# A change to a kernel

A Trainium2 kernel in Tile. Each change is traced through the code before it is run; then its result is given, and at the end why.

## The inputs

From the reference program:

~~~python
D_MODEL = 1024
BATCH = 1
SEQ = 512
DEPTH = 1
CHUNK = 64
Q_BLOCK = 128
SB_HEADS = 8
SB_HEAD_DIM = 64
SB_WIDTH = SB_HEADS * SB_HEAD_DIM
HG_HEADS = 4
HG_HEAD_DIM = 128
HG_WIDTH = HG_HEADS * HG_HEAD_DIM
N_BRANCH = 2
D_FF = 4 * D_MODEL
IN_COLS = 3 * SB_WIDTH + 4 * HG_WIDTH + N_BRANCH * D_MODEL
EPS = 1e-6
DEPTH_2 = 2
GRID_W = 64
CTX_LEN = 256
N_MIXERS = 2
N_A = (DEPTH_2 + 1) // 2
N_B = DEPTH_2 // 2
MLA_HEADS = 8
QK_NOPE = 128
QK_ROPE = 64
V_DIM = 128
QK_DIM = QK_NOPE + QK_ROPE
Q_LORA = 384
KV_LORA = 256
ROPE_THETA = 10000.0
GM_CHUNK = 128
GM_GROUPS = 8
GM_HALF = 2 * D_MODEL
GM_GROUP_DIM = GM_HALF // GM_GROUPS
FFN_HIDDEN = 4 * D_MODEL
N_MOD = 6
_drawn_inputs = setup_inputs
def setup_inputs(seed=0):
    out = dict(first_inputs(seed))
    for name, value in second_inputs(seed + 1).items():
        if name != "x":
            out[name + "_2"] = value
    return out
def setup_inputs(seed=0):
    import zlib
    import numpy as np
    out = dict(_drawn_inputs(seed))
    spreads = {}
    factors = {'b_gate': 6.064,
     'lb_logits': 2.766,
     'hg_norm_g': 3.349,
     'ctx_2': 4.913,
     'norm_mix_g_2': 3.259,
     'mla_q_a_norm_2': 8.0,
     'mla_kv_a_norm_2': 8.0,
     'mla_q_norm_2': 8.0,
     'mla_k_norm_2': 8.0,
     'gm_ln_g_2': 5.454,
     'gm_ln_b_2': 24.207,
     'gm_bs_2': 5.698,
     'norm_ffn_g_2': 4.561}
    for name, (base, spread) in spreads.items():
        noise = np.random.default_rng([zlib.crc32(name.encode()), seed]).standard_normal(out[name].shape)
        drawn = base * np.exp(spread * noise) if base else spread * noise
        out[name] = __import__('jax').numpy.asarray(drawn.astype(out[name].dtype))
    for name, factor in factors.items():
        out[name] = (out[name] * factor).astype(out[name].dtype)
    return out
~~~

## The kernel

This version passes the check below. Parts that the changes do not touch are left out, as marked.

~~~python
from contextlib import ExitStack, contextmanager
import numpy as np
import concourse.bass as bass
import concourse.tile as tile
from concourse import mybir
F32 = mybir.dt.float32
F32R = mybir.dt.float32r
BF16 = mybir.dt.bfloat16
U32 = mybir.dt.uint32
I32 = mybir.dt.int32
AF = mybir.ActivationFunctionType
ALU = mybir.AluOpType
AX = mybir.AxisListType
PSUM = bass.MemoryType.PSUM
T = 512
TC = 256
EPS = 1e-6
ORDER = ("S0", "H0", "S1", "S2", "H1", "S3", "H2", "G0", "H3", "G1")
LEVELS = (64, 32, 16, 8, 4, 2, 1)
COLS = (
    ("g1", 8), ("bg", 16), ("lba", 4), ("lbb", 4), ("hgg", 4), ("g2", 8), ("gf", 8),
    ("ab0", 48), ("ab1", 48), ("nm0", 8), ("nm1", 8), ("nf0", 8), ("nf1", 8),
    ("qan", 3), ("kvan", 2), ("qnn", 1), ("qnp", 1), ("knn", 1), ("knp", 1), ("lng", 16), ("lnb", 16),
)
COL = {}
_at = 0
for _n, _w in COLS:
    COL[_n] = _at
    _at += _w
NCOL = _at
class Kernel:
    def __init__(self, ctx, tc, aps, tap=None):
        self.ctx, self.tc, self.nc, self.a = ctx, tc, tc.nc, aps
        self.tap = tap or (lambda *x: None)
    def S(self, n=T, dt=F32, name="t"):
        return self.sp.tile([128, n], dt, tag="s", name=name)
    def F(self, n=T, dt=F32, name="f", tag="f"):
        return self.fp.tile([128, n], dt, tag=tag, name=name, bufs=self.tags.get(tag))
    def P(self, name="ps"):
        return self.pp.tile([128, 512], F32, tag="ps", name=name)
    def O(self, name="po"):
        return self.pp.tile([128, 512], F32, tag="po", name=name)
    def Q(self, name="pq", tag="pq"):
        return self.pq.tile([128, 512], F32, tag=tag, name=name, bufs=self.banks[tag])
    @contextmanager
    def phase(self, name, banks, **tags):
        tc = self.tc
        with tc.tile_pool(name=f"f{name}", bufs=1, reuse_waits="tile") as self.fp, ExitStack() as es:
            self.tags, self.banks = tags, banks
            self.pq = es.enter_context(tc.tile_pool(name=f"q{name}", bufs=1, space=PSUM, reuse_waits="tile"))
            yield
    def col(self, name, i=0):
        c = COL[name] + i
        return self.cols[:, c:c + 1]
    def tt(self, out, a, b, op, eng=None):
        (eng or self.nc.vector).tensor_tensor(out=out, in0=a, in1=b, op=op)
    def stt(self, out, a, s, b, op0, op1, eng=None):
        (eng or self.nc.vector).scalar_tensor_tensor(out=out, in0=a, scalar=s, in1=b, op0=op0, op1=op1)
    def act(self, out, x, func, scale=1.0, bias=0.0, **k):
        self.nc.scalar.activation(out=out, in_=x, func=func, scale=scale, bias=bias, **k)
    def split_into(self, hi, lo, x, gain=None):
        nc = self.nc
        if gain is None:
            nc.scalar.copy(hi, x)
            self.tt(lo, x, hi.bitcast(F32), ALU.subtract)
        else:
            self.act(hi, x, AF.Copy, scale=gain)
            self.stt(lo, x, gain, hi.bitcast(F32), ALU.mult, ALU.subtract)
    def split(self, x, gain=None, n=T, tag=None):
        if tag is None:
            hi, lo = self.S(n, F32R, "hi"), self.S(n, F32R, "lo")
        else:
            hi, lo = self.F(n, F32R, "hi", tag), self.F(n, F32R, "lo", tag)
        self.split_into(hi, lo, x, gain)
        return hi, lo
    def wload(self, src):
        n = src.shape[-1]
        raw = self.wp.tile([128, 1024], F32, tag="wr", name="wr")[:, :n]
        self.last_load = self.nc.sync.dma_start(raw, src)
        hi = self.wp.tile([128, 1024], F32R, tag="wh", name="wh")[:, :n]
        lo = self.wp.tile([128, 1024], F32R, tag="wl", name="wl")[:, :n]
        self.split_into(hi, lo, raw)
        return hi, lo
    def wsplit(self, w, k, c=128):
        hi, lo = w
        return [(hi[:, i * c:(i + 1) * c], lo[:, i * c:(i + 1) * c]) for i in range(k)]
    def mm3(self, out, ls, rs, start=True, stop=True):
        n = len(ls)
        for i, ((lh, ll), (rh, rl)) in enumerate(zip(ls, rs)):
            self.nc.tensor.matmul(out, lh, rh, start=start and i == 0, stop=False)
            self.nc.tensor.matmul(out, lh, rl, start=False, stop=False)
            self.nc.tensor.matmul(out, ll, rh, start=False, stop=stop and i == n - 1)
    def mm(self, out, l, r, start=True, stop=True):
        self.nc.tensor.matmul(out, l, r, start=start, stop=stop)
    def recip(self, out, x):
        self.nc.vector.reciprocal(out=out, in_=x)
    class Sum:
        def __init__(self, k, n=T):
            self.k, self.n, self.acc = k, n, None
        def add(self, x, gain=1.0):
            k = self.k
            sq = k.S(self.n, name="sq")
            k.act(sq, x, AF.Square, scale=gain)
            if self.acc is None:
                self.acc = sq
            else:
                k.tt(self.acc, self.acc, sq, ALU.add)
    def small(self, n=8, dt=F32, name="c"):
        return self.cp.tile([128, 16], dt, tag="c", name=name)[:, :n]
    def sums(self, acc, n=T, bank=None):
        ps = (bank or self.P)()
        for t in range(n // 128):
            self.mm(ps[:, 2 * t:2 * t + 2], acc[:, 128 * t:128 * t + 128], self.ones[:, 0:2])
        return ps[:, :n // 64]
    def rsqrt(self, out, x, d):
        v = self.nc.vector
        a = self.small(16, name="ra")[:, :x.shape[1]]
        b = self.small(16, name="rb")[:, :x.shape[1]]
        v.tensor_scalar(out=a, in0=x, scalar1=1.0 / d, scalar2=EPS, op0=ALU.mult, op1=ALU.add)
        v.tensor_scalar(out=out.bitcast(I32), in0=a.bitcast(I32), scalar1=-0.5, scalar2=1597463007.0, op0=ALU.mult,
                        op1=ALU.add)
        for _ in range(3):
            self.tt(b, out, out, ALU.mult)
            self.stt(b, b, -0.5, a, ALU.mult, ALU.mult)
            self.stt(out, b, 1.5, out, ALU.add, ALU.mult)
    def spread(self, c, n=T, bank=None):
        k = n // 128
        d = self.S(n, name="diag")
        self.tt(d.rearrange("p (k c) -> p k c", c=128), self.ident[:, None, :].to_broadcast([128, k, 128]),
                c.rearrange("p (k two) -> p k two", two=2)[:, :, 0:1].to_broadcast([128, k, 128]), ALU.mult)
        ps = (bank or self.P)()
        self.mm(ps[:, :n], self.ones, d)
        return ps[:, :n]
    def rstd(self, acc, d, n=T, bank=None):
        c = self.small()[:, :n // 64]
        self.rsqrt(c, self.sums(acc, n, bank), d)
        return self.spread(c, n, bank)
    def mod_gain(self, norm, m, which):
        o = self.kp.tile([128, 8], F32, tag=f"mg{self.uid}", name="mg")
        self.uid += 1
        sc = m[:, 8 * which:8 * which + 8]
        c = COL[norm]
        self.stt(o, sc, 1.0, self.cols[:, c:c + 8], ALU.add, ALU.mult)
        return o
    def modulated(self, xs, r, gains, shifts, n=T, tags=None):
        out = []
        for k in range(8):
            t = self.S(n, name="mod")
            self.stt(t, xs[k], gains[:, k:k + 1], r, ALU.mult, ALU.mult)
            hi, lo = ((self.S(n, F32R, "hl") if tags is None else self.F(n, F32R, "hl", tags[(2 * k + i) % len(tags)]))
                      for i in range(2))
            self.act(hi, t, AF.Identity, bias=shifts[:, k:k + 1])
            self.stt(lo, t, shifts[:, k:k + 1], hi.bitcast(F32), ALU.add, ALU.subtract)
            out.append((hi, lo))
        return out
    def ada_begin(self):
        nc, a = self.nc, self.a
        self.sc = []
        for i in range(2):
            t = self.F(1024, F32, "silu", "silu")
            nc.sync.dma_start(t, a["cc"][i:i + 1, :].to_broadcast([128, 1024]))
            for j in range(2):
                v = t[:, j * 512:(j + 1) * 512]
                s = self.S(name="sg")
                self.act(s, v, AF.Sigmoid)
                self.tt(v, v, s, ALU.mult)
            self.sc.append(t)
    def ada(self, layer, lo, hi):
        nc = self.nc
        for n in range(lo, hi):
            w = self.wp.tile([128, 1024], F32, tag="wr", name="ada")
            nc.sync.dma_start(w, self.a["ada"][layer, n])
            outs = [(self.m[layer], self.sc[0])]
            if layer == 0 and n < 16:
                outs.append((self.m[2], self.sc[1]))
            for m, s in outs:
                d = self.F(1024, BF16, "adaj", "adaj")
                nc.vector.scalar_tensor_tensor(out=d, in0=w, scalar=1.0, in1=s, op0=ALU.mult, op1=ALU.mult,
                                               accum_out=m[:, n:n + 1])
        c = COL[f"ab{layer}"]
        for m in ([self.m[0]] if layer == 0 else [self.m[1]]):
            self.tt(m[:, lo:hi], m[:, lo:hi], self.cols[:, c + lo:c + hi], ALU.add)
        if layer == 0 and lo < 16:
            h = min(hi, 16)
            self.tt(self.m[2][:, lo:h], self.m[2][:, lo:h], self.cols[:, c + lo:c + h], ALU.add)
    def mlp(self, w1, w2, xs, add, scale=None, extra=None, final=None):
        step = [0]
        def ff1(g):
            r = []
            for j in range(8):
                w = self.wload(w1[g * 8 + j])
                ps = self.O() if j % 2 else self.P()
                self.mm3(ps, self.wsplit(w, 8), xs)
                t = self.F(name="relu", tag="relu")
                if scale is None:
                    self.nc.vector.tensor_scalar(out=t, in0=ps, scalar1=0.0, scalar2=None, op0=ALU.max)
                else:
                    self.stt(t, ps, 0.0, scale(), ALU.max, ALU.mult)
                self.act(t, t, AF.Square)
                r.append(self.split(t, tag="f"))
                if extra:
                    extra(step[0])
                    step[0] += 1
            return r
        def ff2(g, acts):
            for m in range(8):
                w = self.wload(w2[g * 8 + m])
                ps = self.Q()
                self.mm3(ps, self.wsplit(w, 8), acts)
                add(m, ps, g == 3)
                if extra:
                    extra(step[0])
                    step[0] += 1
        acts = ff1(0)
        for g in range(4):
            nx = ff1(g + 1) if g < 3 else None
            ff2(g, acts)
            acts = nx
    def run(self):
        nc, tc, ctx, a = self.nc, self.tc, self.ctx, self.a
        self.uid = 0
        self.kp = kp = ctx.enter_context(tc.tile_pool(name="const", bufs=1))
        self.wp = ctx.enter_context(tc.tile_pool(name="w", bufs=3))
        self.sp = ctx.enter_context(tc.tile_pool(name="s", bufs=30))
        self.cp = ctx.enter_context(tc.tile_pool(name="c", bufs=12))
        self.dp = ctx.enter_context(tc.tile_pool(name="d", bufs=1, space=bass.MemoryType.DRAM))
        self.pp = ctx.enter_context(tc.tile_pool(name="ps", bufs=2, space=PSUM))
        self.cols = kp.tile([128, NCOL], F32, tag="cols", name="cols")
        nc.sync.dma_start(self.cols, a["cols"])
        self.ones = kp.tile([128, 128], F32, tag="ones", name="ones")
        nc.vector.memset(self.ones, 1.0)
        self.eps = kp.tile([128, 1], F32, tag="eps", name="eps")
        nc.vector.memset(self.eps, EPS)
        self.ident = kp.tile([128, 128], F32, tag="ident", name="ident")
        nc.sync.dma_start(self.ident, a["ident"])
        self.m = m0, m1, mc = [kp.tile([128, 48], F32, tag=f"m{i}", name="m") for i in range(3)]
        with self.phase("a", dict(wT=3, o=1), xs=16, qv=8, sb=7, hg=16, hm=3, gate=4, lb=1):
            self.mixer_one()
        with self.phase("b", dict(pq=4), f=34, relu=3, silu=2, adaj=2):
            self.mlp_one()
        with self.phase("c", dict(pl=2, pc=1, o=1), cs=2, ckv0=4, ckv1=4, v=16, qz=4, qn=5, k0=8, k1=6, kp0=4, kp1=2, pt=4,
                        pr=4, sm=4, rq=2):
            self.mla(m0, mc)
        with self.phase("d", dict(pq=4), f=34, relu=3, silu=2, adaj=2):
            self.mla_out(m0)
            self.tap("x2", self.x)
            self.modulated_mlp(0, m0)
        self.tap("x3", self.x)
        with self.phase("e", dict(pq=4), f=38, big=3, st=4, mv=4, rv=4, b=2):
            self.gmlp(m1)
        self.tap("x4", self.x)
        with self.phase("f", dict(pq=4), f=40, relu=4):
            self.modulated_mlp(1, m1)
    def mlp_one(self):
        nc, a, h = self.nc, self.a, self.x
        xs = [self.split(h[m], self.col("g2", m)) for m in range(8)]
        self.tap("h", h)
        ssq, r2 = self.ss, []
        def scale():
            if not r2:
                r = self.S(name="rstd")
                nc.scalar.copy(r, self.rstd(ssq.acc, 1024))
                r2.append(r)
            return r2[0]
        self.ada_begin()
        s1, s2 = self.Sum(self), self.Sum(self)
        def add(m, ps, last):
            self.tt(h[m], h[m], ps, ALU.add)
            if last:
                s1.add(h[m])
                s2.add(h[m], self.col("gf", m))
        def extra(i):
            if 4 <= i < 52:
                self.ada(0, i - 4, i - 3)
        self.mlp(a["ff1"], a["ff2"], xs, add, scale, extra)
        self.tap("h2", h)
        c1, c2 = self.small(), self.small()
        p2 = self.sums(s2.acc)
        self.rsqrt(c1, self.sums(s1.acc), 1024)
        self.tt(c2, c1, p2, ALU.mult)
        self.tt(c2, c2, c1, ALU.mult)
        c3 = self.small()
        self.rsqrt(c3, c2, 1024)
        self.tt(c3, c3, c1, ALU.mult)
        self.h, self.c1, self.c2 = h, c1, c3
    def mixer_one(self):
        nc, tc, a = self.nc, self.tc, self.a
        xs, ssq = [], self.Sum(self)
        for k in range(8):
            x = self.S(name="x")
            nc.sync.dma_start(x, a["xT"][k])
            xs.append(self.split(x, self.col("g1", k), tag="xs"))
            ssq.add(x)
        state = {}
        def norm():
            if not state:
                state["r"] = self.S(name="rstd")
                nc.scalar.copy(state["r"], self.rstd(ssq.acc, 1024))
            return state["r"]
        def feat(m, name="u", tag="f"):
            w = self.wload(a["w_in"][m])
            ps = self.P()
            self.mm3(ps, self.wsplit(w, 8), xs)
            t = self.F(name=name, tag=tag)
            self.tt(t, ps, norm(), ALU.mult)
            return t
        qz = [self.F(T, F32R, "qz", "qv") for _ in range(4)]
        vz = [self.F(T, F32R, "vz", "qv") for _ in range(4)]
        for i in range(4):
            nc.gpsimd.memset((qz[i][64:128] if i < 2 else qz[i][0:64]).bitcast(F32), 0.0)
            o = 64 if i < 2 else 0
            nc.gpsimd.memset(vz[i].rearrange("p (t c) -> p t c", c=128)[:, :, o:o + 64].bitcast(F32), 0.0)
        osb, ohg, part, merged = [], [], [], []
        self.hgrn_begin()
        def gated(b, m, o, w, tag):
            t = feat(28 + 8 * b + m, "gate", tag)
            self.act(t, t, AF.Sigmoid, bias=self.col("bg", 8 * b + m))
            ps = self.Q("pg", "wT")
            self.mm3(ps, self.wsplit(self.wload(a[w][m]), 4), o)
            self.tt(t, t, ps, ALU.mult)
            return t
# ... lines 322 to 338 left out
        self.x, self.ss = [], self.Sum(self)
# ... lines 340 to 408 left out
        small = self.F(16, name="small", tag="lb")
# ... lines 410 to 421 left out
    def hgrn(self, h, f, iv, q, g):
# ... lines 423 to 430 left out
        self.act(k, f, AF.Sigmoid, scale=-1.0)
# ... lines 432 to 441 left out
        f2 = self.S(name="f2")
# ... lines 443 to 474 left out
        for l in range(8):
            ps = self.O("sc")
            if l < 7:
                w = LEVELS[l]
                x = self.F(name="x", tag="hg")
                B = lambda y: y.rearrange("p (c t) -> p c t", t=2 * w)
                ref = B(b)[:, :, w - 1:w].to_broadcast([128, T // (2 * w), w])
                self.tt(B(x)[:, :, 0:w], ref, B(b)[:, :, 0:w], ALU.subtract, nc.gpsimd)
                self.tt(B(x)[:, :, w:], B(b)[:, :, w:], ref, ALU.subtract, nc.gpsimd)
                self.act(x, x, AF.Exp)
                self.tt(B(x)[:, :, 0:w], B(x)[:, :, 0:w], B(k)[:, :, 0:w], ALU.mult)
                self.tt(B(x)[:, :, w:], B(x)[:, :, w:], B(q)[:, :, w:], ALU.mult)
                ls = rs = x
            else:
                ls, rs = k, q
            for j in range(4):
                c = slice(128 * j, 128 * j + 128)
                self.mm(ps[:, c], ls[:, c], rs[:, c])
            nc.vector.copy_predicated(C3(sT), masks[l], C3(ps))
        o = self.O("o")
        for j in range(4):
            c = slice(128 * j, 128 * j + 128)
            self.mm(o[:, c], v[j], sT[:, c], stop=j == 0)
            if j:
                self.mm(o[:, c], st[:, 128 * j - 128:128 * j], qe[:, c], start=False)
        self.tap(f"ohr{h}", [o])
        ss = self.Sum(self)
        ss.add(o)
        oo = self.S(name="oo")
        self.act(oo, o, AF.Copy, scale=self.col("hgg", h))
        self.tt(oo, oo, self.rstd(ss.acc, 128, bank=self.O), ALU.mult)
        self.tt(oo, oo, g, ALU.mult)
        self.tap(f"ohg{h}", [oo])
        return oo
    def residual(self, m, ps, gate):
        self.stt(self.x[m], ps, gate, self.x[m], ALU.mult, ALU.add)
    def modulated_mlp(self, layer, m):
        nc, a = self.nc, self.a
        r = self.rstd(self.ss.acc, 1024)
        xs = self.modulated(self.x, r, self.mod_gain(f"nf{layer}", m, 4), m[:, 24:32])
        self.ss = self.Sum(self)
        if layer == 0:
            self.ada_begin()
        def add(i, ps, last):
            self.residual(i, ps, m[:, 40 + i:41 + i])
            if last:
                if layer == 0:
                    self.ss.add(self.x[i])
                else:
                    nc.sync.dma_start(a["out"][i], self.x[i])
        def extra(i):
            if layer == 0 and 4 <= i < 52:
                self.ada(1, i - 4, i - 3)
        self.mlp(a["f1"][layer], a["f2"][layer], xs, add, None, extra)
    def mla(self, m, mc):
        nc, a = self.nc, self.a
        gs = self.mod_gain("nm0", m, 1)
        gh = self.kp.tile([128, 8], F32, tag="gh", name="gh")
        self.tt(gh, gs, self.cols[:, COL["gf"]:COL["gf"] + 8], ALU.mult)
        r = self.spread(self.c2)
        xs = self.modulated(self.h, r, gh, m[:, 0:8], tags=["pt"] * 4 + ["k0"] * 8 + ["kp0"] * 4)
        r = self.spread(self.c1)
        self.saved = self.dp.tile([8, 128, T], F32, tag="saved", name="saved")
        for k in range(8):
            self.stt(self.h[k], self.h[k], self.col("gf", k), r, ALU.mult, ALU.mult)
            nc.sync.dma_start(self.saved[k], self.h[k])
        self.tap("y1", self.h)
# ... lines 542 to 545 left out
        sel = self.kp.tile([128, 8], F32, tag="sel", name="sel")
        nc.sync.dma_start(sel, a["sel"])
        swap = [(i + 16) % 32 for i in range(32)]
        def rope(x):
            s = self.S(name="rot")
            nc.vector.stream_shuffle(s, x, swap)
            self.tt(s, s, sin, ALU.mult, nc.gpsimd)
            self.tt(x, x, cos, ALU.mult)
            self.tt(x, x, s, ALU.add)
        cq, ss = [], self.Sum(self)
        for i in range(3):
            w = self.wload(a["wq_a"][i])
            ps = self.P()
            self.mm3(ps, self.wsplit(w, 8), xs)
            ss.add(ps)
            cq.append(self.split(ps, self.col("qan", i)))
        rcq = self.kp.tile([128, 8], F32, tag="rcq", name="rcq")
        self.rsqrt(rcq, self.sums(ss.acc), 384)
        rb = rcq.rearrange("p (t two) -> p t two", two=2)[:, :, 0:1].to_broadcast([128, 4, 2])
        NS = (T, TC)
        def keys(xs, z):
            n = NS[z]
            raw, ss = [], self.Sum(self, n)
            for i in range(2):
                w = self.wload(a["wkv_a"][i])
                ps = self.P()
                self.mm3(ps[:, :n], self.wsplit(w, 8), xs)
                ss.add(ps[:, :n])
                t = self.S(n, name="ckv")
                self.act(t, ps[:, :n], AF.Copy, scale=self.col("kvan", i))
                raw.append(t)
            w = self.wload(a["wkv_a"][2])
            ps = self.P()
            self.mm3(ps[:, :n], self.wsplit(w, 8), xs)
            pe, pe2 = self.F(n, name="pe", tag=f"pe{z}"), self.F(n, name="pe2", tag=f"pz{z}")
            self.act(pe2, ps[:, :n], AF.Square)
            self.act(pe, ps[:, :n], AF.Copy, scale=self.col("knp"))
            r = self.rstd(ss.acc, 256, n)
            c = []
            for i in range(2):
                self.tt(raw[i], raw[i], r, ALU.mult)
                c.append(self.split(raw[i], n=n, tag=f"ckv{z}"))
            if z == 0:
# ... lines 589 to 605 left out
        H = lambda x: x.rearrange("p (h c) -> p h c", h=2)
        def prepare(p):
# ... lines 608 to 635 left out
            I = self.ident[:, None, :]
# ... lines 637 to 706 left out
        def attend(vs, kn, kpe, qn, q4, rq):
            for h in range(2):
                o = self.Q("o", "o")
                for half in range(2):
# ... lines 711 to 738 left out
                    for j in range(0, 6, 2):
                        ps = self.O(name="pT")
                        for b in range(2):
                            for i in range(2):
                                at = 256 * b + 128 * i
                                nc.tensor.transpose(ps[:, at:at + 128],
                                                    probs[i][:, 128 * (j + b):128 * (j + b) + 128], self.ident)
                        pt = self.split(ps, tag="pt")
                        c = slice(128 * h, 128 * h + 128)
                        for b in range(2):
                            v = vs[j + b]
                            self.mm3(o[:, 256 * half:256 * half + 256], [(v[0][:, c], v[1][:, c])],
                                     [(H(pt[0])[:, b], H(pt[1])[:, b])], start=j + b == 0, stop=j + b == 5)
                self.tap(f"om{len(self.o)}", [o])
                r = self.S(name="o")
                nc.scalar.copy(r, o)
                self.o.append(r)
        now = prepare(0)
        for p in range(4):
            nxt = prepare(p + 1) if p < 3 else None
            attend(*now)
            now = nxt
    def mla_out(self, m):
        nc = self.nc
        o = [self.split(x, tag="f") for x in self.o]
        self.ss, self.x = self.Sum(self), []
        for i in range(8):
            w = self.wload(self.a["wo"][i])
            ps = self.P()
            self.mm3(ps, self.wsplit(w, 8), o)
            x = self.S(name="x")
            nc.sync.dma_start(x, self.saved[i])
            self.x.append(x)
            self.residual(i, ps, m[:, 16 + i:17 + i])
            self.ss.add(x)
    def gmlp(self, m):
        nc, a = self.nc, self.a
        r = self.rstd(self.ss.acc, 1024)
        xs = self.modulated(self.x, r, self.mod_gain("nm1", m, 1), m[:, 0:8])
        ws = self.F(1024, name="ws", tag="big")
        nc.sync.dma_start(ws, a["gws"])
        bs = self.F(1024, name="bs", tag="big")
        nc.sync.dma_start(bs, a["gbs"].to_broadcast([128, 1024]))
        rs = self.F(1024, name="rs", tag="big")
        for i in range(2):
            ps = self.P()
            self.mm(ps, self.ones, ws[:, 512 * i:512 * i + 512])
            nc.scalar.copy(rs[:, 512 * i:512 * i + 512], ps)
        v = [[None] * 4 for _ in range(4)]
        st = [self.F(24, name="st", tag="st") for t in range(4)]
        for n in range(4):
            ps = [self.Q() for _ in range(4)]
            for kp in range(4):
                hi, lo = self.wload(a["gw_v"][n, kp])
                for t in range(4):
                    for i in range(2):
                        xh, xl = xs[2 * kp + i]
                        c = slice(128 * t, 128 * t + 128)
                        self.mm3(ps[t], [(xh[:, c], xl[:, c])],
                                 [(hi[:, 512 * i:512 * i + 512], lo[:, 512 * i:512 * i + 512])],
                                 start=kp == 0 and i == 0, stop=kp == 3 and i == 1)
            for t in range(4):
                v[t][n] = self.F(name="v")
                self.act(v[t][n], ps[t], AF.Gelu)
                nc.vector.bn_stats(out=st[t][:, 6 * n:6 * n + 6], in_=v[t][n])
        for t in range(4):
            mv = self.F(2, name="mv", tag="mv")
            nc.vector.bn_aggr(out=mv, in_=st[t])
            s = self.F(2, name="rv", tag="rv")
            self.rsqrt(s[:, 0:1], mv[:, 1:2], 1)
            for n in range(4):
                nc.vector.tensor_scalar(out=v[t][n], in0=v[t][n], scalar1=mv[:, 0:1], scalar2=s[:, 0:1],
                                        op0=ALU.subtract, op1=ALU.mult)
        um = []
        for c in range(16):
            w = self.wload(a["gw_u"][c])
            ps = self.P()
            self.mm3(ps, self.wsplit(w, 8), xs)
            u = self.S(name="gu")
            self.act(u, ps, AF.Gelu)
            g = c // 2
            gs = slice(128 * g, 128 * g + 128)
            pm = self.Q()
            for t in range(4):
                self.mm(pm[:, 128 * t:128 * t + 128], v[t][c // 4][:, 128 * (c % 4):128 * (c % 4) + 128], ws[:, gs])
            b = self.F(128, name="b", tag="b")
            self.stt(b, rs[:, gs], self.col("lnb", c), bs[:, gs], ALU.mult, ALU.add)
            t = self.S(name="mx")
            t3, p3 = (y.rearrange("p (n q) -> p n q", q=128) for y in (t, pm))
            self.stt(t3, p3, self.col("lng", c), b[:, None, :].to_broadcast([128, 4, 128]), ALU.mult, ALU.add)
            self.tt(u, u, t, ALU.mult)
            self.tap(f"um{c}", [u])
            um.append(self.split(u, tag="f"))
        self.ss = self.Sum(self)
        for i in range(8):
            ps = self.P()
            for g in range(2):
                w = self.wload(a["gw_o"][i, g])
                self.mm3(ps, self.wsplit(w, 8), um[8 * g:8 * g + 8], start=g == 0, stop=g == 1)
            self.residual(i, ps, m[:, 16 + i:17 + i])
            self.ss.add(self.x[i])
def _stat(w):
    k, m = w.shape
    return w.reshape(k // 128, 128, m // 128, 128).transpose(2, 1, 0, 3).reshape(m // 128, 128, k)
def _mov(w):
    k, n = w.shape
    return w.reshape(k // 256, 2, 128, n // 512, 512).transpose(3, 0, 2, 1, 4).reshape(n // 512, k // 256, 128, 1024)
def _down(w):
    return w.reshape(4, 8, 128, 8, 128).transpose(0, 3, 2, 1, 4).reshape(32, 128, 1024)
def _rope():
    half = 32
    inv = (np.float32(10000.0) ** (-np.arange(0, half, 2, dtype=np.float32) / np.float32(half))).astype(np.float32)
    row = np.repeat(np.arange(T // 64, dtype=np.float32), 64)
    col = np.tile(np.arange(64, dtype=np.float32), T // 64)
    ar, ac = row[:, None] * inv, col[:, None] * inv
    ang = np.concatenate([ar, ar, ac, ac], axis=1)
    sign = np.where((np.arange(64) // 16) % 2 == 0, -1.0, 1.0).astype(np.float32)
    return np.tile(np.cos(ang).T, (2, 1)), np.tile((np.sin(ang) * sign).T, (2, 1))
def layout(i):
    d = {}
    d["xT"] = i["x"][0].T.reshape(8, 128, T)
    d["ctxT"] = i["ctx_2"][0].T.reshape(8, 128, TC)
    d["w_in"] = _stat(i["w_in"][0])
    d["w_osb"], d["w_ohg"], d["w_out"] = (_stat(i[n][0]) for n in ("w_o_sb", "w_o_hg", "w_out"))
    d["ff1"], d["ff2"] = _stat(i["w_ff1"][0]), _down(i["w_ff2"][0])
    d["cc"] = np.stack([i["c_2"][0], i["c_ctx_2"]])
    d["ada"] = i["ada_w_2"].transpose(0, 2, 1).reshape(2, 48, 128, 1024)
# ... lines 866 to 886 left out
    vec = dict(g1=i["norm1_g"][0], bg=i["b_gate"][0], lba=lb[0], lbb=lb[1], hgg=i["hg_norm_g"][0],
# ... lines 888 to 890 left out
               qnn=qn[:128], qnp=np.tile(qn[128:], 2), knn=kn[:128], knp=np.tile(kn[128:], 2),
# ... lines 892 to 895 left out
    lo = np.arange(128) < 64
# ... lines 897 to 902 left out
def kernel(**inputs):
# ... lines 904 to 907 left out
    aps = {n[3:]: nc.dram_tensor(n, x.shape, mybir.dt.from_np(x.dtype), kind="ExternalInput").ap()
           for n, x in arrays.items()}
    aps["out"] = nc.dram_tensor("out_T", (8, 128, T), F32, kind="ExternalOutput").ap()
# ... lines 911 to 916 left out
~~~

## The check

Each version is built for the chip and then run in the instruction-level simulator with its race detector on. The run must end, and the outputs must be finite and agree with the reference within bounds. A version can fail by a data race, a semaphore race, a deadlock, NaN or inf, wrong values, a read of memory that it has not written, or a refusal by the build. The simulator fills memory that was never written with NaN and refuses most reads of bytes that still belong to an earlier tile. Tile gives a tile its slot at its first write; tiles of one tag take their slots in the order in which the code first writes them, while other ready work may be reordered; a deadlock over slots is found when the kernel is built.

## Change 1, to the kernel above

~~~diff
--- before.py
+++ after.py
@@ -16,6 +16,7 @@
 TC = 256
 EPS = 1e-6
 ORDER = ("S0", "H0", "S1", "S2", "H1", "S3", "H2", "G0", "H3", "G1")
+HALF = (slice(0, TC), slice(TC, T))
 LEVELS = (64, 32, 16, 8, 4, 2, 1)
 COLS = (
     ("g1", 8), ("bg", 16), ("lba", 4), ("lbb", 4), ("hgg", 4), ("g2", 8), ("gf", 8),
@@ -28,6 +29,8 @@
     COL[_n] = _at
     _at += _w
 NCOL = _at
+def cut(rs, c):
+    return [(h[:, c], l[:, c]) for h, l in rs]
 class Kernel:
     def __init__(self, ctx, tc, aps, tap=None):
         self.ctx, self.tc, self.nc, self.a = ctx, tc, tc.nc, aps
@@ -73,14 +76,24 @@
             hi, lo = self.F(n, F32R, "hi", tag), self.F(n, F32R, "lo", tag)
         self.split_into(hi, lo, x, gain)
         return hi, lo
-    def wload(self, src):
+    def wraw(self, src):
         n = src.shape[-1]
         raw = self.wp.tile([128, 1024], F32, tag="wr", name="wr")[:, :n]
         self.last_load = self.nc.sync.dma_start(raw, src)
+        return raw
+    def wload(self, src):
+        n = src.shape[-1]
+        raw = self.wraw(src)
         hi = self.wp.tile([128, 1024], F32R, tag="wh", name="wh")[:, :n]
         lo = self.wp.tile([128, 1024], F32R, tag="wl", name="wl")[:, :n]
         self.split_into(hi, lo, raw)
         return hi, lo
+    def wkeep(self, src):
+        raw, out = self.wraw(src), []
+        for i in range(2):
+            w = self.split(raw[:, 512 * i:512 * i + 512], tag="f")
+            out += self.wsplit(w, 4)
+        return out
     def wsplit(self, w, k, c=128):
         hi, lo = w
         return [(hi[:, i * c:(i + 1) * c], lo[:, i * c:(i + 1) * c]) for i in range(k)]
@@ -97,14 +110,14 @@
     class Sum:
         def __init__(self, k, n=T):
             self.k, self.n, self.acc = k, n, None
-        def add(self, x, gain=1.0):
+        def add(self, x, gain=1.0, c=slice(None)):
             k = self.k
             sq = k.S(self.n, name="sq")
-            k.act(sq, x, AF.Square, scale=gain)
+            k.act(sq[:, c], x[:, c], AF.Square, scale=gain)
             if self.acc is None:
                 self.acc = sq
             else:
-                k.tt(self.acc, self.acc, sq, ALU.add)
+                k.tt(self.acc[:, c], self.acc[:, c], sq[:, c], ALU.add)
     def small(self, n=8, dt=F32, name="c"):
         return self.cp.tile([128, 16], dt, tag="c", name=name)[:, :n]
     def sums(self, acc, n=T, bank=None):
@@ -115,10 +128,12 @@
     def rsqrt(self, out, x, d):
         v = self.nc.vector
         a = self.small(16, name="ra")[:, :x.shape[1]]
-        b = self.small(16, name="rb")[:, :x.shape[1]]
         v.tensor_scalar(out=a, in0=x, scalar1=1.0 / d, scalar2=EPS, op0=ALU.mult, op1=ALU.add)
-        v.tensor_scalar(out=out.bitcast(I32), in0=a.bitcast(I32), scalar1=-0.5, scalar2=1597463007.0, op0=ALU.mult,
-                        op1=ALU.add)
+        self.newton(out, a)
+    def newton(self, out, a):
+        b = self.small(16, name="rb")[:, :a.shape[1]]
+        self.nc.vector.tensor_scalar(out=out.bitcast(I32), in0=a.bitcast(I32), scalar1=-0.5, scalar2=1597463007.0,
+                                     op0=ALU.mult, op1=ALU.add)
         for _ in range(3):
             self.tt(b, out, out, ALU.mult)
             self.stt(b, b, -0.5, a, ALU.mult, ALU.mult)
@@ -142,6 +157,41 @@
         c = COL[norm]
         self.stt(o, sc, 1.0, self.cols[:, c:c + 8], ALU.add, ALU.mult)
         return o
+    def first(self, ps, ws, xs):
+        for c in HALF:
+            for p, w in zip(ps, ws):
+                self.mm3(p[:, c], w, cut(xs, c))
+    def down(self, srcs, rs, bank, add, done, whole=4):
+        for m in range(whole):
+            ps = bank()
+            for i, src in enumerate(srcs[m]):
+                self.mm3(ps, self.wsplit(self.wload(src), 8), rs[8 * i:8 * i + 8], i == 0, i == len(srcs[m]) - 1)
+            add(m, ps, slice(0, T))
+        kept = {}
+        for z, c in enumerate(HALF):
+            for m in range(whole, 8):
+                ps = bank()[:, :TC]
+                for i, src in enumerate(srcs[m]):
+                    if z == 0:
+                        kept[m, i] = self.wkeep(src) if i == 0 else self.wsplit(self.wload(src), 8)
+                    self.mm3(ps, kept[m, i], cut(rs[8 * i:8 * i + 8], c), i == 0, i == len(srcs[m]) - 1)
+                add(m, ps, c)
+            done(z)
+    def renorm(self, norm, m, which, layer=0):
+        self.xs = [(self.S(T, F32R, "hl"), self.S(T, F32R, "hl")) for _ in range(8)]
+        gains, shifts = self.mod_gain(norm, m, which + 1), m[:, 8 * which:8 * which + 8]
+        def done(z):
+            r = self.rstd(self.ss.acc[:, HALF[z]], 1024, TC)
+            self.modulate(self.xs, self.x, r, gains, shifts, HALF[z])
+        return done
+    def modulate(self, out, xs, r, gains, shifts, c):
+        n = c.stop - c.start
+        for k in range(8):
+            t = self.S(n, name="mod")
+            self.stt(t, xs[k][:, c], gains[:, k:k + 1], r, ALU.mult, ALU.mult)
+            hi, lo = (x[:, c] for x in out[k])
+            self.act(hi, t, AF.Identity, bias=shifts[:, k:k + 1])
+            self.stt(lo, t, shifts[:, k:k + 1], hi.bitcast(F32), ALU.add, ALU.subtract)
     def modulated(self, xs, r, gains, shifts, n=T, tags=None):
         out = []
         for k in range(8):
@@ -183,14 +233,25 @@
         if layer == 0 and lo < 16:
             h = min(hi, 16)
             self.tt(self.m[2][:, lo:h], self.m[2][:, lo:h], self.cols[:, c + lo:c + h], ALU.add)
-    def mlp(self, w1, w2, xs, add, scale=None, extra=None, final=None):
+    def mlp(self, w1, w2, xs, add, scale=None, extra=None, done=None, halves=True):
         step = [0]
+        def tick():
+            if extra:
+                extra(step[0])
+                step[0] += 1
         def ff1(g):
             r = []
             for j in range(8):
-                w = self.wload(w1[g * 8 + j])
-                ps = self.O() if j % 2 else self.P()
-                self.mm3(ps, self.wsplit(w, 8), xs)
+                if g == 0 and halves:
+                    if j == 0:
+                        ps3 = [self.P(), self.O(), self.P()]
+                        self.first(ps3, [self.wsplit(self.wload(w1[i]), 8) for i in range(3)], xs)
+                if g == 0 and halves and j < 3:
+                    ps = ps3[j]
+                else:
+                    w = self.wload(w1[g * 8 + j])
+                    ps = self.O() if j % 2 else self.P()
+                    self.mm3(ps, self.wsplit(w, 8), xs)
                 t = self.F(name="relu", tag="relu")
                 if scale is None:
                     self.nc.vector.tensor_scalar(out=t, in0=ps, scalar1=0.0, scalar2=None, op0=ALU.max)
@@ -198,19 +259,19 @@
                     self.stt(t, ps, 0.0, scale(), ALU.max, ALU.mult)
                 self.act(t, t, AF.Square)
                 r.append(self.split(t, tag="f"))
-                if extra:
-                    extra(step[0])
-                    step[0] += 1
+                tick()
             return r
         def ff2(g, acts):
+            if g == 3 and done:
+                self.down([[w2[g * 8 + m]] for m in range(8)], acts, self.Q,
+                          lambda m, ps, c: add(m, ps, c, True), done)
+                return
             for m in range(8):
                 w = self.wload(w2[g * 8 + m])
                 ps = self.Q()
                 self.mm3(ps, self.wsplit(w, 8), acts)
-                add(m, ps, g == 3)
-                if extra:
-                    extra(step[0])
-                    step[0] += 1
+                add(m, ps, slice(0, T), g == 3)
+                tick()
         acts = ff1(0)
         for g in range(4):
             nx = ff1(g + 1) if g < 3 else None
@@ -264,25 +325,33 @@
             return r2[0]
         self.ada_begin()
         s1, s2 = self.Sum(self), self.Sum(self)
-        def add(m, ps, last):
-            self.tt(h[m], h[m], ps, ALU.add)
+        m0 = self.m[0]
+        def add(m, ps, c, last):
+            self.tt(h[m][:, c], h[m][:, c], ps, ALU.add)
             if last:
-                s1.add(h[m])
-                s2.add(h[m], self.col("gf", m))
+                s1.add(h[m], c=c)
+                s2.add(h[m], self.col("gf", m), c=c)
         def extra(i):
             if 4 <= i < 52:
                 self.ada(0, i - 4, i - 3)
-        self.mlp(a["ff1"], a["ff2"], xs, add, scale, extra)
+        self.c1 = self.kp.tile([128, 8], F32, tag="c1", name="c1")
+        gs = self.kp.tile([128, 8], F32, tag="gh", name="gh")
+        def done(z):
+            if z == 0:
+                self.xs = [(self.S(T, F32R, "hl"), self.S(T, F32R, "hl")) for _ in range(8)]
+                self.tt(gs, self.mod_gain("nm0", m0, 1), self.cols[:, COL["gf"]:COL["gf"] + 8], ALU.mult)
+            c = HALF[z]
+            a, e = self.small(16), self.small(16)
+            for i, x in enumerate((s1, s2)):
+                self.nc.vector.tensor_scalar(out=a[:, 4 * i:4 * i + 4], in0=self.sums(x.acc[:, c], TC), scalar1=1.0 / 1024,
+                                             scalar2=EPS if i == 0 else None, op0=ALU.mult, **(dict(op1=ALU.add) if i == 0 else {}))
+            self.stt(a[:, 4:8], a[:, 0:4], EPS, a[:, 4:8], ALU.mult, ALU.add)
+            self.newton(e[:, 0:8], a[:, 0:8])
+            self.nc.vector.tensor_copy(out=self.c1[:, 4 * z:4 * z + 4], in_=e[:, 0:4])
+            self.modulate(self.xs, h, self.spread(e[:, 4:8], TC), gs, m0[:, 0:8], c)
+        self.h = h
+        self.mlp(a["ff1"], a["ff2"], xs, add, scale, extra, done, False)
         self.tap("h2", h)
-        c1, c2 = self.small(), self.small()
-        p2 = self.sums(s2.acc)
-        self.rsqrt(c1, self.sums(s1.acc), 1024)
-        self.tt(c2, c1, p2, ALU.mult)
-        self.tt(c2, c2, c1, ALU.mult)
-        c3 = self.small()
-        self.rsqrt(c3, c2, 1024)
-        self.tt(c3, c3, c1, ALU.mult)
-        self.h, self.c1, self.c2 = h, c1, c3
     def mixer_one(self):
         nc, tc, a = self.nc, self.tc, self.a
         xs, ssq = [], self.Sum(self)
@@ -506,33 +575,33 @@
         self.tt(oo, oo, g, ALU.mult)
         self.tap(f"ohg{h}", [oo])
         return oo
-    def residual(self, m, ps, gate):
-        self.stt(self.x[m], ps, gate, self.x[m], ALU.mult, ALU.add)
+    def residual(self, m, ps, gate, c):
+        self.stt(self.x[m][:, c], ps, gate, self.x[m][:, c], ALU.mult, ALU.add)
     def modulated_mlp(self, layer, m):
         nc, a = self.nc, self.a
-        r = self.rstd(self.ss.acc, 1024)
-        xs = self.modulated(self.x, r, self.mod_gain(f"nf{layer}", m, 4), m[:, 24:32])
+        xs = self.xs
         self.ss = self.Sum(self)
         if layer == 0:
             self.ada_begin()
-        def add(i, ps, last):
-            self.residual(i, ps, m[:, 40 + i:41 + i])
+        def add(i, ps, c, last):
+            self.residual(i, ps, m[:, 40 + i:41 + i], c)
             if last:
                 if layer == 0:
-                    self.ss.add(self.x[i])
+                    self.ss.add(self.x[i], c=c)
                 else:
                     nc.sync.dma_start(a["out"][i], self.x[i])
         def extra(i):
             if layer == 0 and 4 <= i < 52:
                 self.ada(1, i - 4, i - 3)
-        self.mlp(a["f1"][layer], a["f2"][layer], xs, add, None, extra)
+        state = []
+        def done(z):
+            if not state:
+                state.append(self.renorm("nm1", self.m[1], 0))
+            state[0](z)
+        self.mlp(a["f1"][layer], a["f2"][layer], xs, add, None, extra, done if layer == 0 else None)
     def mla(self, m, mc):
         nc, a = self.nc, self.a
-        gs = self.mod_gain("nm0", m, 1)
-        gh = self.kp.tile([128, 8], F32, tag="gh", name="gh")
-        self.tt(gh, gs, self.cols[:, COL["gf"]:COL["gf"] + 8], ALU.mult)
-        r = self.spread(self.c2)
-        xs = self.modulated(self.h, r, gh, m[:, 0:8], tags=["pt"] * 4 + ["k0"] * 8 + ["kp0"] * 4)
+        xs = self.xs
         r = self.spread(self.c1)
         self.saved = self.dp.tile([8, 128, T], F32, tag="saved", name="saved")
         for k in range(8):
@@ -553,10 +622,10 @@
             self.tt(x, x, cos, ALU.mult)
             self.tt(x, x, s, ALU.add)
         cq, ss = [], self.Sum(self)
+        pq = [self.P(), self.O(), self.P()]
+        self.first(pq, [self.wsplit(self.wload(a["wq_a"][i]), 8) for i in range(3)], xs)
         for i in range(3):
-            w = self.wload(a["wq_a"][i])
-            ps = self.P()
-            self.mm3(ps, self.wsplit(w, 8), xs)
+            ps = pq[i]
             ss.add(ps)
             cq.append(self.split(ps, self.col("qan", i)))
         rcq = self.kp.tile([128, 8], F32, tag="rcq", name="rcq")
@@ -763,18 +832,16 @@
         o = [self.split(x, tag="f") for x in self.o]
         self.ss, self.x = self.Sum(self), []
         for i in range(8):
-            w = self.wload(self.a["wo"][i])
-            ps = self.P()
-            self.mm3(ps, self.wsplit(w, 8), o)
             x = self.S(name="x")
             nc.sync.dma_start(x, self.saved[i])
             self.x.append(x)
-            self.residual(i, ps, m[:, 16 + i:17 + i])
-            self.ss.add(x)
+        def add(i, ps, c):
+            self.residual(i, ps, m[:, 16 + i:17 + i], c)
+            self.ss.add(self.x[i], c=c)
+        self.down([[self.a["wo"][i]] for i in range(8)], o, self.P, add, self.renorm("nf0", m, 3))
     def gmlp(self, m):
         nc, a = self.nc, self.a
-        r = self.rstd(self.ss.acc, 1024)
-        xs = self.modulated(self.x, r, self.mod_gain("nm1", m, 1), m[:, 0:8])
+        xs = self.xs
         ws = self.F(1024, name="ws", tag="big")
         nc.sync.dma_start(ws, a["gws"])
         bs = self.F(1024, name="bs", tag="big")
@@ -788,9 +855,13 @@
         st = [self.F(24, name="st", tag="st") for t in range(4)]
         for n in range(4):
             ps = [self.Q() for _ in range(4)]
-            for kp in range(4):
-                hi, lo = self.wload(a["gw_v"][n, kp])
-                for t in range(4):
+            wv = {}
+            for kp, ts in (((0, (0, 1)), (1, (0, 1)), (2, (0, 1)), (0, (2, 3)), (1, (2, 3)), (2, (2, 3)), (3, range(4))) if n == 0
+                           else [(kp, range(4)) for kp in range(4)]):
+                if kp not in wv:
+                    wv[kp] = self.wload(a["gw_v"][n, kp])
+                hi, lo = wv[kp]
+                for t in ts:
                     for i in range(2):
                         xh, xl = xs[2 * kp + i]
                         c = slice(128 * t, 128 * t + 128)
@@ -830,13 +901,10 @@
             self.tap(f"um{c}", [u])
             um.append(self.split(u, tag="f"))
         self.ss = self.Sum(self)
-        for i in range(8):
-            ps = self.P()
-            for g in range(2):
-                w = self.wload(a["gw_o"][i, g])
-                self.mm3(ps, self.wsplit(w, 8), um[8 * g:8 * g + 8], start=g == 0, stop=g == 1)
-            self.residual(i, ps, m[:, 16 + i:17 + i])
-            self.ss.add(self.x[i])
+        def add(i, ps, c):
+            self.residual(i, ps, m[:, 16 + i:17 + i], c)
+            self.ss.add(self.x[i], c=c)
+        self.down([[a["gw_o"][i, g] for g in range(2)] for i in range(8)], um, self.P, add, self.renorm("nf1", m, 3), 7)
 def _stat(w):
     k, m = w.shape
     return w.reshape(k // 128, 128, m // 128, 128).transpose(2, 1, 0, 3).reshape(m // 128, 128, k)
~~~

### Trace

1. Hunks in the diff's order.
- `HALF` and `cut`: column halves 0:256 and 256:512.
- `wraw`/`wload`/`wkeep`: `wload` is split in two; `wkeep` puts a [128,1024] weight into four 512-wide tiles of tag `f`.
- `Sum.add` takes a column slice `c`. `rsqrt` is split, giving `newton`.
- `first`, `down`, `renorm`, `modulate`: half-width matmul groups, and `self.xs` as 16 S tiles.
- `mlp`: three banks P, O, P for the first half-split; `down` for g==3 when `done` is given; `tick`.
- `mlp_one`: computes `c1`, `gh` and the next `xs` per half.
- `residual` gains `c`; `modulated_mlp`, `mla` and `gmlp` use `self.xs`.

2. `wkeep`, tag `f`. Two `split` calls make 2 hi and 2 lo, four tiles per weight, and `wsplit(w, 4)` twice gives the eight blocks in order.
- Phase b, g=3: acts are 8·2=16 tiles, kept weights for m=4..7 are 4·4=16, so 32 of f=34. The g=2 acts end with `ff2(2)`, issued before.
- Phase d, `mla_out`: `self.o` holds 4 pairs × 2 heads = 8, split into 16, plus 16 kept: 32 of 34. At its MLP end, again 32 of 34.
- Phase e: `um` is 32 and only m=7, i==0 is kept: 36 of 38. The `v` tiles have their last reader in the c=12..15 matmuls, before the kept tiles' first writes.

3. Weight slots, bufs=3. `first` holds three `wh` and three `wl`: exactly three. In `gmlp` with n==0, kp 0, 1, 2 are loaded, used for t 0,1 and then t 2,3; kp 3 is loaded after the last use of kp 0, so its slot comes from an earlier instruction. In `down` for `gmlp`, `kept[7,1]` holds one `wh`/`wl` from z=0 to z=1, and no load comes between.

4. PSUM accumulation. Does the second half's start spoil the first? In `first`, each p gets 24 matmuls on 0:256, then 24 on 256:512. The Trainium skill's PSUM page says a `first_mm` clears the bits of the whole bank and leaves data. The first half's group has finished, and TensorE writes land in issue order, so its sums stay. In `gmlp`, the four t groups sit in four Q banks; each starts at kp==0, i==0 and stops at kp==3, i==1. In `down`, each half has its own bank.

5. PSUM slots. `first` in `mlp` takes two `ps` and one `po`. A `scale()` call needing P while both are held would be dangerous, but `mlp_one` passes `False` for `halves`, and the modulated MLPs pass `scale=None`. In `mla`, `r = self.spread(self.c1)` holds one `ps` until eight stts finish; none of them needs `pq`. `done` takes P for sums, then P for the spread; each has its readers directly behind.

6. Is any half of an accumulator unwritten? `self.acc = sq` keeps a tile of which only `c` was written. In every `down`, m=0 is whole (`whole` is 4 or 7), so the first `sq` is written over 0:512. Later `sq[:, c]` is read only at `c`. `done(0)` reads columns 0:256 after all eight m have added there; `done(1)` likewise for 256:512.

7. The modulation vectors. The g==3 path returns without `tick`. Ticks left: four ff1 of 8 plus three ff2 of 8, 56 in all. `extra` needs 4..51, so all 48 columns are issued before `ff2(3)`. `mod_gain("nm0", m0, 1)` and `renorm("nm1", self.m[1], 0)` are traced inside `done`, thus after their writers. `which` 0 gives gain columns 8:16, shift 0:8; `which` 3 gives 32:40 and 24:32, as the removed calls did.

8. The algebra in `mlp_one`. With M1 and M2 the means, the old product was rsqrt(M2/(M1+EPS)+EPS)·rsqrt(M1+EPS), which is rsqrt(M2+EPS·(M1+EPS)). The new code forms a[0:4]=M1+EPS and a[4:8]=a[0:4]·EPS+M2, and `newton` runs over all eight. Both sums have width 256//64=4. `c1[:, 4z:4z+4]` keeps the two-columns-per-128 layout: token tile 2z sits at column 4z. `spread(e[:, 4:8], TC)` has k=2. Each form matches.

9. S slots, 30.
- End of `mlp_one`: h 8, two accumulators, new xs 16: 26, with transient `sq`, diag and `mod`. The old 16 xs and the rstd tile end at ff1(3), issued earlier.
- `mla_out` and MLP ends: x 8, accumulator 1, xs 16: 25.
- `mla`: xs 16 now stay in S where F tags were used, with h 8 and cq 6 plus an accumulator: 31 if h were held. But h is released by its stores to `saved`, which depend on `c1` and on the earlier work on h, and precede the cq writes. After that, keys z=0 has 16+6, two raw, an accumulator and temporaries, about 27.
- Lines 589 to 605 are left out, so the context tiles' S demand cannot be counted. With the xs tiles freed after `keys(xs, 0)`, S would be as free as before; a context load placed before that would be tight.

10. Names. `self.h`, `self.c1`, `self.xs` are set before `mla`. `c2`, `gs` and `gh` leave `mla`; no printed later line reads them, though 542-545 and 589-605 are unseen. Both printed `residual` call forms pass `c`, and the layer-1 `add` gets `slice(0, T)` with `last` from ordinary `ff2`, so `out` is stored once per i.

11. Operands. `modulate` reads PSUM `r` and SBUF `xs[k][:, c]` on VectorE: one PSUM tensor input, as the Trainium skill's PSUM page requires. Halves begin 1024 bytes apart, so they are element aligned. Reads of xs by `first` use the same slice that `modulate` has written; `gmlp` t 0,1 reads 0:256 only. Full-width reads, as in `keys`, follow both `done` calls, and Tile orders them by access.

12. Weighing. No printed line leads to a failure. The riskiest new access is the 16 xs tiles in the S pool across phase c; the stores of h to `saved`, issued ahead of cq, release the eight slots it needs. The remaining doubt is S demand in the unseen context lines, which would show as a deadlock. A pass is expected.

Verdict before the run: it passes the check (chance of passing: 80 in 100).

### Result

The version passed the check.

## Why change 1 passed

A near version deadlocked:

~~~text
DeadlockException: Deadlock detected!
Tile ps_4195 (needed by I-4196, InstMatmult from kernel.py::107) is waiting for a slot of tag 'ps' (without tag= or offset=, a tile's tag is its name) of pool 'ps' (bufs=2); all of that tag's slots are held by ps_4027, ps_4029.
Tile po_4328 (needed by I-4329, InstMatmult from kernel.py::103) is waiting for a slot of tag 'po' (without tag= or offset=, a tile's tag is its name) of pool 'ps' (bufs=2); all of that tag's slots are held by po_4028, po_4244.
[cut]
~~~

From that version to this one:

~~~diff
--- before.py
+++ after.py
@@ -234,5 +234,5 @@
             h = min(hi, 16)
             self.tt(self.m[2][:, lo:h], self.m[2][:, lo:h], self.cols[:, c + lo:c + h], ALU.add)
-    def mlp(self, w1, w2, xs, add, scale=None, extra=None, done=None):
+    def mlp(self, w1, w2, xs, add, scale=None, extra=None, done=None, halves=True):
         step = [0]
         def tick():
@@ -243,9 +243,9 @@
             r = []
             for j in range(8):
-                if g == 0 and done:
+                if g == 0 and halves:
                     if j == 0:
                         ps3 = [self.P(), self.O(), self.P()]
                         self.first(ps3, [self.wsplit(self.wload(w1[i]), 8) for i in range(3)], xs)
-                if g == 0 and done and j < 3:
+                if g == 0 and halves and j < 3:
                     ps = ps3[j]
                 else:
@@ -351,5 +351,5 @@
             self.modulate(self.xs, h, self.spread(e[:, 4:8], TC), gs, m0[:, 0:8], c)
         self.h = h
-        self.mlp(a["ff1"], a["ff2"], xs, add, scale, extra, done)
+        self.mlp(a["ff1"], a["ff2"], xs, add, scale, extra, done, False)
         self.tap("h2", h)
     def mixer_one(self):
~~~

The likeliest place to break was `first` in `ff1`. It holds `ps3 = [self.P(), self.O(), self.P()]`, which is both `ps` slots and one `po` slot. A `ps3` bank becomes free only after its relu read. With a scale, that read is `self.stt(t, ps, 0.0, scale(), ALU.max, ALU.mult)`. On its first call in `mlp_one`, `scale()` runs `self.rstd(ssq.acc, 1024)`, whose `sums` asks `self.P` for a third `ps` tile.

The passing line is `self.mlp(a["ff1"], a["ff2"], xs, add, scale, extra, done, False)`. With `halves` false, one bank is taken at a time, so a `ps` slot remains for the sums. The modulated MLPs keep `halves=True` but pass `None` as scale, so their relu asks for no bank.

The near version tested `g == 0 and done`, and `mlp_one` passes `done`. Its message fits: ps_4195 waits while ps_4027 and ps_4029 hold both slots, likely `ps3[0]` and `ps3[2]`. po_4028 is likely `ps3[1]`, and po_4244 the next odd `j`.

The rule comes from the message, with bufs=2 from the code: a tile waits until a slot of its tag is released. The build stopped, so that version has no program for a chip.

The trace in hindsight. The forecast was right. Step 5 decided it: it counted "two `ps` and one `po`" and closed the danger of `scale()` with `False` for `halves` and with `scale=None`, which is the very fault of the near version. 

Recounted: 32 of 34 and 36 of 38 `f` tiles; 24 matmuls per half; 56 ticks against 48 columns; 26 S tiles at the end of `mlp_one`, and 31 in `mla` if `h` were still held, against 30 slots.

Step 9's doubt about S demand in `mla`, and step 10's about `c2`, `gs` and `gh`, rested on left-out lines. The pass settles both for the build and the simulator; a chip run is not run.

To carry over. When a change holds several PSUM tiles of one tag before their first reader, check whether producing any operand of that reader, a lazily computed one included, needs another slot of the same tag.
